# A change to a kernel

A Trainium2 kernel in raw Bass. Each change is traced through the code before it is run; then its result is given, and at the end why.

## The inputs

From the reference program:

~~~python
D_MODEL = 2048
BATCH = 1
SEQ = 256
DEPTH = 1
CTX_LEN = 256
GRID_W = 64
MIX_WIDTH = D_MODEL
MLSTM_HEAD_DIM = 128
MLSTM_HEADS = (MIX_WIDTH // 2) // MLSTM_HEAD_DIM
MLSTM_WIDTH = MLSTM_HEADS * MLSTM_HEAD_DIM
MLSTM_CHUNK = 128
DIFF_V_DIM = 128
DIFF_QK_DIM = DIFF_V_DIM // 2
DIFF_HEADS = (MIX_WIDTH - MLSTM_WIDTH) // DIFF_V_DIM
DIFF_WIDTH = DIFF_HEADS * DIFF_V_DIM
ROPE_FREQS = DIFF_QK_DIM // 4
ROPE_BASE = 10000.0
Q_BLOCK = 128
D_FF = 5632
CONV_W = 3
N_MOD = 6
EPS = 1e-6
OFF_MQ = 0
OFF_MK = MLSTM_WIDTH
OFF_MV = 2 * MLSTM_WIDTH
OFF_MO = 3 * MLSTM_WIDTH
OFF_MG = 4 * MLSTM_WIDTH
OFF_DQ = OFF_MG + 4 * MLSTM_HEADS
OFF_DK = OFF_DQ + DIFF_HEADS * 2 * DIFF_QK_DIM
OFF_DV = OFF_DK + DIFF_HEADS * 2 * DIFF_QK_DIM
IN_COLS = OFF_DV + DIFF_WIDTH
DEPTH_2 = 2
ROPE_THETA = 10000.0
GQA_HEADS = 8
GQA_KV_HEADS = 2
GQA_GROUP = GQA_HEADS // GQA_KV_HEADS
GQA_HEAD_DIM = 128
GQA_WIDTH = GQA_HEADS * GQA_HEAD_DIM
MLA_HEADS = 8
MLA_NOPE_DIM = 128
MLA_ROPE_DIM = 64
def setup_inputs(seed=0):
    out = dict(first_inputs(seed))
    for name, value in second_inputs(seed + 1).items():
        if name != "x":
            out[name + "_2"] = value
    return out
def setup_inputs(seed=0):
    import zlib
    import numpy as np
    out = dict(_drawn_inputs(seed))
    spreads = {}
    factors = {'g_pre_mix': 4.003,
     'g_post_mix': 3.4,
     'conv_qk_b': 8.0,
     'g_mlstm': 6.493,
     'lambda_q1': 8.0,
     'lambda_k1': 2.952,
     'lambda_q2': 2.944,
     'g_diff': 4.935,
     'g_pre_ffn': 2.818,
     'g_post_ffn': 3.78,
     'conv_ffn_b': 7.447,
     'ctx_2': 4.299,
     'b_ada_2': 8.0,
     'norm_g_2': 8.0,
     'q_gain_2': 8.0,
     'k_gain_2': 8.0,
     'cq_gain_2': 8.0,
     'ckv_gain_2': 8.0,
     'w_uq_2': 3.735,
     'final_g_2': 2.911}
    for name, (base, spread) in spreads.items():
        noise = np.random.default_rng([zlib.crc32(name.encode()), seed]).standard_normal(out[name].shape)
        drawn = base * np.exp(spread * noise) if base else spread * noise
        out[name] = __import__('jax').numpy.asarray(drawn.astype(out[name].dtype))
    for name, factor in factors.items():
        out[name] = (out[name] * factor).astype(out[name].dtype)
    return out
~~~

## The kernel

This version passes the check below. Parts that the changes do not touch are left out, as marked.

~~~python
import math
from contextlib import ExitStack
import numpy as np
import concourse.bass as bass
from concourse import mybir
F32 = mybir.dt.float32
F32R = mybir.dt.float32r
I32 = mybir.dt.int32
ACT = mybir.ActivationFunctionType
ALU = mybir.AluOpType
AX_X = mybir.AxisListType.X
P = 128
D = 2048
KT = D // P
LAT_TILES = (0, 1)
ALL_TILES = (0, 1, 2, 3)
CTX_TILES = (2, 3)
TOK = 4 * P
HEADS = 8
# ... lines 20 to 28 left out
RAW_SLOTS = 7
SPLIT_SLOTS = 4
MOD_COLS = 3
MOD_ROWS = 32 * MOD_COLS + 1
# ... lines 33 to 37 left out
TURN_AFTER = 2
LEAD = 4
LAM_INIT = 0.8 - 0.6 * math.exp(-0.0)
C_IDENT, C_TRIU, C_TRIL = 0, 128, 256
# ... lines 42 to 67 left out
        for at, n in ((C_GROPE, 32), (C_MROPE, 16)):
# ... lines 69 to 76 left out
class Group:
    def __init__(self, kind, w, ktiles, col, width, tiles, lhs, act, dve, pe=None, pool=None, store=None):
        self.kind, self.w, self.ktiles, self.col, self.width = kind, w, ktiles, col, width
        self.tiles, self.lhs = tiles, lhs
        self.act, self.dve, self.pe, self.pool, self.store = act, dve, pe, pool, store
        self.n_units = ktiles if kind == "F" else (ktiles + UNIT_K - 1) // UNIT_K
        self.units = []
        self.slots = []
        self.fmas = []
        self.both, self.fma, self.prefill = 0, None, None
        self.w_row, self.turn_rows, self.copy_rows = None, None, None
        self.turn_at = 0
        self.late = False
        self.rows = None
        self.fill_at = 0
        self.init_at = 0
        self.bank = 0
        self.number = None
        self.leave_after = LEAVE_AFTER
        self.leave_units = None
# ... lines 97 to 102 stand in the diff
        self.plains = {}
        self.banks_from = None
        self.sums_from = None
def leave_step(steps, at, g):
# ... lines 107 to 110 left out
class Phase:
    def __init__(self, steps, side, first, then, hooks):
        self.steps = steps
        self.hooks = hooks
# ... lines 115 to 118 left out
        self.early = 0
        self.ready = None
# ... lines 121 to 130 left out
        for at, (g, j) in enumerate(steps):
            if j == g.n_units - 1:
                turn = g.turn_at if g.kind == "F" else min(at + TURN_AFTER, end)
                leave = min(turn + SUM_LEAVE_AFTER, end) if g.kind == "F" else leave_step(steps, at, g)
# ... lines 135 to 141 stand in the diff
                    self.row_leaves.setdefault(leave, []).append(g)
                if g.store is not None:
                    self.stores.setdefault(min(leave + 1, end), []).append(g)
                if g.prefill is not None:
                    self.prefills.setdefault(g.fill_at, []).append(g)
            if j == 0 and g.pool is not None:
                self.inits.setdefault(g.init_at if g.kind == "F" else at, []).append(g)
def build(nc, A):
    ctx = ExitStack()
    with ctx:
        def sem(name):
            return ctx.enter_context(nc.semaphore(name))
        BASE = 16512
        KB = 1024
        S0 = BASE
        R0 = S0 + 14144
        H0 = R0 + 64 * KB
        W0 = H0 + 64 * KB
        SPARE = W0 + 64 * KB
        def place(name, shape, at, dt=F32):
            return nc.alloc_sbuf_tensor_at(name, shape, dt, offset=at)
        bank = ctx.enter_context(nc.psum_tensor("bank", [P, 8 * 512], F32))
        banks = [bank[:, 512 * i:512 * i + 512] for i in range(8)]
        at = [S0]
        def small(name, cols, dt=F32, rows=P):
# ... lines 167 to 170 left out
        vecT = small("vecT", 608)
# ... lines 172 to 176 left out
        tiny = small("tiny", 128)
# ... lines 178 to 180 left out
        ident = cst[:, C_IDENT:C_IDENT + P]
# ... lines 182 to 186 left out
        modv = mod[:, :].rearrange("p (v k c) -> p v k c", v=12, k=KT)
# ... lines 188 to 193 left out
        unit_used = sem("unit_used")
        plain_used = sem("plain_used")
        evac_act = sem("evac_act")
        evac_dve = sem("evac_dve")
# ... lines 198 to 205 left out
        sum_evac = sem("sum_evac")
# ... lines 207 to 221 left out
        second_squared = sem("second_squared")
        norm_res = sem("norm_res")
        res_out = sem("res_out")
        fin_out = sem("fin_out")
# ... lines 226 to 232 stand in the diff
        pool_order = sem("pool_order")
        lat_rs = sem("lat_rs")
        lat_tr = sem("lat_tr")
        lat_hi = sem("lat_hi")
# ... lines 237 to 245 left out
        norm_scale = sem("norm_scale")
# ... lines 247 to 291 left out
        def chain(eng, who, ins):
            counts[who] += 1
            ins.then_inc(order[who], 1)
            eng.wait_ge(order[who], counts[who])
# ... lines 296 to 299 left out
        program = []
        stage_count = [0]
        def stage(early=None, ready=None, fill=0, joined=False, **engines):
            stage_count[0] += 1
            program.append(("stage", (early, ready, fill, joined), engines))
        counted = {"main": 0, "slot": 0, "unit": 0, "fma": 0, "sum": 0, "group": 0, "mod": 0, "plain": 0, "rows": 0}
# ... lines 306 to 405 left out
        def rsqrt(dve, ms, y, t, scale):
            rsqrt_start(dve, ms, y, t, scale)
            rsqrt_steps(dve, ms, y, t, 2)
        def head_norms(dve, parts, stats, scratch, after=None):
# ... lines 410 to 490 left out
        V_GMIX, V_GFFN, V_NORM = 64, 80, (96, 112)
# ... lines 492 to 533 left out
        stage(early={"act": s0_act_loads}, pool=s0_pool, pe=s0_pe, act=s0_act, dve=s0_dve)
        neg_lam = lam[:, 5:6]
        tc = {"pe": 5, "act": 3, "dve": 6, "pool": 0}
        def step(who, n=1):
# ... lines 538 to 547 left out
                    def pool(e, i=i, col=col):
                        if i >= 2:
                            e.wait_ge(mod_out, i - 1)
                        e.dma_start(mrow[i % 2][32 * MOD_COLS:MOD_ROWS, :], b[:, col:col + 512]).then_inc(bias_landed[i % 2], 16)
                    def act(e, g, i=i):
                        if i >= 2:
                            e.wait_ge(mod_out, i - 1)
                        e.activation(mrow[i % 2][0:32 * MOD_COLS, :], banks[g.bank][0:32 * MOD_COLS, :], ACT.Copy).then_inc(row_ready, 1)
# ... lines 556 to 578 left out
        def sum_groups(w, b, pair, blk, vec=None, both=0, row=None, gain=None):
# ... lines 580 to 695 left out
            def pool(e):
                e.wait_ge(rows_stored, 16 * need)
                for i in range(n):
                    e.dma_start(dst[:, i, :], gate_rows[row + i:row + i + 1, :].broadcast_to([P, D])).then_inc(gate_landed, 16)
            return pool
        fill = {}
        n_seen = {"k": KT, "sq": 1, "res": 0}
        def join_hooks(steps, parts):
            hooks = {"pe": {}, "act": {}, "dve": {}, "pool": {}}
            for who, at, what in parts(lambda g, j: steps.index((g, j))):
                hooks[who].setdefault(at, []).append(what)
            return hooks
        def norm_join(group0, X, nt, z, tmp, hi, lo, gain, v_shift, v_scale, pre, late, spin):
            kb = n_seen["k"]
            n_seen["k"] += KT
            b0 = 4 - 4 * (counted["main"] % 2)
# ... lines 712 to 714 left out
            def scale_dve(q):
# ... lines 716 to 722 left out
            def late_scale(e):
                late.dve(e, late)
                e.wait_ge(sum_evac, late.number + 1)
                sc = modv[:, v_scale]
                g = vecT[:, gain:gain + KT].unsqueeze(2).broadcast_to([P, KT, 2])
                e.scalar_tensor_tensor(sc, sc, 1.0, g, ALU.add, ALU.mult).then_inc(norm_scale, 1)
# ... lines 729 to 738 left out
            def turn_pe(q):
# ... lines 740 to 748 left out
            scales = n_seen["scale"] = n_seen.get("scale", 0) + 1
            def affine_act(q):
                def act(e):
                    e.wait_ge(norm_scale, scales)
                    for k in (2 * q, 2 * q + 1):
# ... lines 754 to 756 left out
                        for a, b, c in segs:
                            last = e.activation(tmp[:, k % 4, a:b], banks[b0 + k % 4][:, a:b], ACT.Identity,
                                                bias=modv[:, v_shift, k, c:c + 1], scale=modv[:, v_scale, k, c:c + 1])
# ... lines 760 to 762 left out
                def pool(e):
                    k = 2 * q + 1
                    e.wait_ge(norm_aff, kb + k + 1)
                    e.tensor_copy(hi[:, k, 0:w], tmp[:, k % 4, 0:w]).then_inc(norm_hi, 1)
                return pool
            def split_dve(q):
                def dve(e):
                    for k in (2 * q, 2 * q + 1):
                        if k % 2:
                            e.wait_ge(norm_hi, (kb + k + 1) // 2)
                        else:
                            e.wait_ge(norm_aff, kb + k + 1)
                            chain(e, "dve", e.tensor_copy(hi[:, k, 0:w], tmp[:, k % 4, 0:w]))
                        e.tensor_tensor(lo[:, k, 0:w], tmp[:, k % 4, 0:w], hi[:, k, 0:w].bitcast(F32),
                                        ALU.subtract).then_inc(norm_split, 1)
                return dve
            def hooks(steps):
                def parts(at):
# ... lines 781 to 784 left out
                    for q in range(KT // 2):
# ... lines 786 to 788 left out
                        yield "pool", later, cast_pool(q)
                        yield "dve", later, split_dve(q)
                        if q + 2 < KT // 2:
                            yield "dve", later, scale_dve(q + 2)
                return join_hooks(steps, parts)
# ... lines 794 to 799 stand in the diff
            def pe(e, bank):
                e.wait_ge(lat_lo, n - 1)
                for t in range(len(tiles)):
                    mm = e.transpose(bank[:, P * t:P * t + P], X[:, t, P * k:P * k + P], ident)
                mm.then_inc(lat_tr, 1)
            def act(e, bank):
                e.wait_ge(lat_tr, n)
                e.activation(hi[:, k, 0:w], bank[:, 0:w], ACT.Copy, scale=vecT[:, scale + k:scale + k + 1]).then_inc(lat_hi, 1)
            def dve(e, bank):
                e.wait_ge(lat_hi, n)
                e.scalar_tensor_tensor(lo[:, k, 0:w], bank[:, 0:w], vecT[:, scale + k:scale + k + 1],
                                       hi[:, k, 0:w].bitcast(F32), ALU.mult, ALU.subtract).then_inc(lat_lo, 1)
            return pe, act, dve
        def rows_piece(X, hi, lo):
            n = n_seen["lat"] = n_seen.get("lat", 0) + 1
            def pe(e, bank):
                e.wait_ge(lat_lo, n - 1)
                for t in range(4):
                    mm = e.transpose(bank[:, P * t:P * t + P], X[:, t, :], ident)
                mm.then_inc(lat_tr, 1)
            def act(e, bank):
                e.wait_ge(lat_tr, n)
                e.activation(hi[:, :], bank[:, :], ACT.Copy).then_inc(lat_hi, 1)
            def dve(e, bank):
                e.wait_ge(lat_hi, n)
                e.tensor_tensor(lo[:, :], bank[:, :], hi[:, :].bitcast(F32), ALU.subtract).then_inc(lat_lo, 1)
            return pe, act, dve
        def turn_join(group0, X, tiles, hi, lo, order, held=0, more=None):
            base = n_seen.setdefault("cat", 0)
            n_seen["cat"] += KT
            nt = len(tiles)
            b0 = 4 - 4 * (counted["main"] % 2)
            w = P * nt
            def turn_pe(q):
# ... lines 834 to 845 left out
                def act(e):
                    for i in (2 * q, 2 * q + 1):
                        e.wait_ge(cat_tr, base + i + 1)
                        e.activation(hi[:, 2 * order[q] + i % 2, 0:w], banks[b0 + i % 4][:, 0:w], ACT.Copy).then_inc(cat_hi_done, 1)
# ... lines 850 to 858 left out
            def hooks(steps):
                def parts(at):
# ... lines 861 to 868 left out
            def ready(e, k):
                e.wait_ge(cat_lo_done, base + k + 1)
            def turned(e):
# ... lines 872 to 874 left out
            def act(e, g):
                for j, t in enumerate(g.tiles):
                    if j % 2 == 0:
                        last = e.activation(dst(t), banks[g.bank + j][:, 0:g.width], func)
                last.then_inc(evac_act, 1)
            return act
        def dve_copies(dst):
            def dve(e, g):
                for j, t in enumerate(g.tiles):
                    if j % 2 == 1:
                        last = e.tensor_copy(dst(t), banks[g.bank + j][:, 0:g.width])
                last.then_inc(evac_dve, 1)
# ... lines 887 to 890 left out
            def act(e, g):
                for j, t in enumerate(g.tiles):
                    last = e.activation(dst(t), banks[g.bank + j][:, 0:g.width], ACT.Copy)
                last.then_inc(evac_act, 1)
            def dve(e, g):
                e.sem_inc(evac_dve, 1)
            return Group("A", w, ktiles, col, width, tiles, lhs, act, dve)
        a_items, a_heads, a_kheads = [0], [0], [0]
        def attention(nheads, qtiles, key_tiles, comps, scale, q_of, k_of, v_of, out_of, bufs, group=1, pool=None, extra={}, ahead=0, probs_free=None):
# ... lines 900 to 1063 left out
            def pe(e, h):
                if h > 0:
                    e.wait_ge(a_qcopy, hb + h)
                for n in range(nq):
                    mm = e.transpose(q_bank[:, P * n:P * n + P], qr_of(h, n), ident)
                mm.then_inc(a_prep, 1)
# ... lines 1070 to 1136 left out
        def layer_attention(entry, qtiles, keys_of, queries, v_of, out_of, bufs, gates, gate_col, gates_out, extra={}, ahead=0, probs_free=None):
# ... lines 1138 to 1287 left out
        sums_l1 = [sum_groups(w_ada[1], b_ada[1:2, :], 1, blk, vec=9 + blk, both=1) for blk in range(2)]
# ... lines 1289 to 1295 left out
        QK = KT // 4
# ... lines 1297 to 1307 left out
            def dve(e):
                e.tensor_scalar(x1[:, t, :], x1[:, t, :], tiny[:, 56 + t:57 + t], None, ALU.mult).then_inc(norm_x, 1)
# ... lines 1310 to 1322 left out
            def act(e):
                e.wait_ge(norm_tr, k + 1)
                e.activation(xT[:, k, :], banks[2 + k % XB][:, :], ACT.Copy).then_inc(norm_copy[0], 1)
            return act
        def start_copy_dve(k):
            def dve(e):
                e.wait_ge(norm_tr, k + 1)
                e.tensor_copy(xT[:, k, :], banks[2 + k % XB][:, :]).then_inc(norm_copy[1], 1)
            return dve
        def start_scales(q):
            def dve(e):
                sc = modv[:, 1, QK * q:QK * q + QK, :]
                g = vecT[:, V_GMIX + QK * q:V_GMIX + QK * q + QK].unsqueeze(2).broadcast_to([P, QK, 2])
                e.wait_ge(mod_evac_dve, 2 * q + 2)
                e.scalar_tensor_tensor(sc, sc, 1.0, g, ALU.add, ALU.mult).then_inc(norm_mod, 1)
# ... lines 1338 to 1351 left out
            def pool(e):
                e.wait_ge(norm_aff, k + 1)
                e.tensor_copy(hT_hi[:, k, :], tmp1[:, k % 4, :]).then_inc(norm_hi, 1)
# ... lines 1355 to 1366 left out
            def pe(e):
                e.wait_ge(norm_split, k + 2)
# ... lines 1369 to 1377 left out
        gs = []
# ... lines 1379 to 1412 left out
        units = [unit for m in mods for unit in whole(m)]
# ... lines 1414 to 1424 left out
        hooks = {"pe": {}, "act": {}, "dve": {}, "pool": {}}
# ... lines 1426 to 1431 left out
        for at, k0, k1 in ((9, 0, 6), (12, 6, 12), (15, 12, 16)):
# ... lines 1433 to 1458 left out
        at = len(start) + 8
# ... lines 1460 to 1465 left out
        dq0.bank, dk0.bank = 2, 4
# ... lines 1467 to 1513 left out
            def act(e, g):
                ap(e, g)
                e.wait_ge(conv_in, 4 * n + 4)
                e.sem_inc(evac_act, 1)
# ... lines 1518 to 1544 left out
            def act(e, g):
                for j in (0, 2):
                    last = e.activation(mv[:, j, 4 * q:4 * q + 4, 0:HD],
                                        banks[g.bank + j][:, :].rearrange("p (h d) -> p h d", d=HD), ACT.Copy)
                last.then_inc(evac_act, 1)
            def dve(e, g):
                for j in (1, 3):
                    last = e.tensor_copy(mv[:, j, 4 * q:4 * q + 4, 0:HD],
                                         banks[g.bank + j][:, :].rearrange("p (h d) -> p h d", d=HD))
                last.then_inc(evac_dve, 1)
            return Group("A", w_in, KT, 2048 + 512 * q, 512, ALL_TILES, lhs1, act, dve)
        def act_only(dst, func):
            def act(e, g):
                for j, t in enumerate(g.tiles):
                    last = e.activation(dst(t), banks[g.bank + j][:, 0:g.width], func)
                last.then_inc(evac_act, 1)
            def dve(e, g):
                e.wait_ge(unit_used, g.units[-1] + 1)
                e.sem_inc(evac_dve, 1)
# ... lines 1564 to 1655 left out
            def dve(e):
                e.tensor_tensor(f[:, :, sh:P], a_[:, :, sh:P], a_[:, :, 0:P - sh], ALU.max)
                e.tensor_copy(f[:, :, 0:sh], a_[:, :, 0:sh])
                e.tensor_tensor(b[:, :, 0:P - sh], b_[:, :, 0:P - sh], b_[:, :, sh:P], ALU.max)
                chain(e, "dve", e.tensor_copy(b[:, :, P - sh:P], b_[:, :, P - sh:P]))
# ... lines 1661 to 1725 left out
            def pe(e):
                e.wait_ge(t_dve, g_dve + n)
# ... lines 1728 to 1942 left out
        stage(fill=SPLIT_SLOTS, pe=m_pe, act=m_act, pool=m_pool, dve=m_dve)
# ... lines 1944 to 1957 left out
            def pool(e):
                aux_dmas(e, [(X[:, 0:2, :], x_src.rearrange("(t p) d -> p t d", p=P))])
                gate_load(gate, row, 1, stored)(e)
# ... lines 1961 to 1980 left out
        def residual(last_group, u, X, out, junk, need, ctx_done=None):
# ... lines 1982 to 2010 left out
            def pool(e):
                e.wait_ge(norm_res, rb + 4)
                aux_dmas(e, [(x_spill.rearrange("(t p) d -> p t d", p=P), out[:, 0:2, :])])
# ... lines 2014 to 2050 left out
            def act(e, g):
                e.activation(out[:, 0, :], banks[g.bank][:, :], ACT.Copy).then_inc(evac_act, 1)
            def dve(e, g):
                e.tensor_copy(out[:, 1, :], banks[g.bank + 1][:, :]).then_inc(evac_dve, 1)
# ... lines 2055 to 2110 left out
        gs = []
# ... lines 2112 to 2132 left out
        def res2(e):
            e.wait_ge(prods, FF_TILES // 4)
            e.wait_ge(unit_used, gs_up[-1].units[-1] + 1)
# ... lines 2136 to 2138 left out
        def ctx_load(e):
            e.wait_ge(unit_used, gs_down[3].units[ctx_free - 1] + 1)
            e.dma_start(X3[:, 2:4, :], A["ctx_2"][0].rearrange("(t p) d -> p t d", p=P)).then_inc(ctx2_landed, 16)
        def ctx_squares(t):
            def act(e):
                e.wait_ge(ctx2_landed, 16)
                b = gs_down[3].bank
                for i in range(4):
                    chain(e, "act", e.activation(banks[b + 2 + i % 2][:, :], X3[:, 2 + t, 512 * i:512 * i + 512], ACT.Square,
                                                 accum_out=tiny[:, 12 + 4 * t + i:13 + 4 * t + i]))
                e.sem_inc(ctx_sq, 1)
# ... lines 2150 to 2153 left out
        def down_hooks(steps):
            def parts(at):
                yield "pool", at(gs_down[3], ctx_free), ctx_load
                yield "act", at(gs_down[3], ctx_free + 7), ctx_squares(0)
                yield "act", at(gs_down[3], ctx_free + 9), ctx_squares(1)
            return join_hooks(steps, parts)
        sums_l0[1][1].late = True
        gemms(gs_down, sums_l0[1], lead=12, tail=12, first=res2, hooks=down_hooks, ready=ready_prods, prev=gs_up[-2:], fill=3)
# ... lines 2162 to 2167 stand in the diff
            qt = LAT_TILES if last else ALL_TILES
            nq = len(qt)
            hi = place(tag + "_hT_hi", [P, KT, TOK], RA, F32R)
            lo = place(tag + "_hT_lo", [P, KT, TOK], RA + 32 * KB, F32R)
            tmp = place(tag + "_tmp", [P, 4, TOK], RB + 40 * KB)
# ... lines 2173 to 2189 left out
            def squares(e, g, stat, parts):
                n = len(g.tiles)
                for j in list(range(0, n, 2)) + list(range(1, n, 2)):
                    if j == 1:
                        e.wait_ge(evac_dve, g.number + 1)
# ... lines 2195 to 2218 left out
            gs = [Group("A", w, KT, 1024, 512, ALL_TILES, lhs, kv_act, kv_dve)]
# ... lines 2220 to 2226 left out
            for i, (c, dcol) in enumerate(((1536, 0), (2048, 512), (3648, 1024), (4160, 1536))):
                n = n_gst[0]
                n_gst[0] += 1
                def g_act(e, g, i=i, n=n):
# ... lines 2231 to 2234 left out
                    x_.then_inc(evac_act, 1)
                def g_dve(e, g):
                    e.wait_ge(unit_used, g.units[-1] + 1)
                    e.sem_inc(evac_dve, 1)
                def g_pool(e, g, n=n, dcol=dcol):
                    e.wait_ge(evac_act, g.number + 1)
# ... lines 2241 to 2251 left out
            def pre_pool(e):
                aux_dmas(e, [(qg[:, :], A["q_gain_2"][l:l + 1, :].broadcast_to([P, HD])),
                             (kg[:, :], A["k_gain_2"][l:l + 1, :].broadcast_to([P, HD]))])
            q_group, kr_group = gs[2], gs[5]
# ... lines 2256 to 2263 stand in the diff
                e.wait_ge(evac_act, q_group.number + 1)
                e.wait_ge(aux_landed, need)
                rsqrt_start(e, ms_h, y_h, t_h, 1.0 / HD)
            def heads_rsqrt_rest(e):
                rsqrt_steps(e, ms_h, y_h, t_h, 2)
            def heads_scale(heads, gain):
                def dve(e):
                    for x, y in heads:
                        last = e.scalar_tensor_tensor(x, x, y, gain, ALU.mult, ALU.mult)
                    chain(e, "dve", last)
# ... lines 2274 to 2277 left out
            def kr_rope(e):
                e.wait_ge(evac_act, kr_group.number + 1)
# ... lines 2280 to 2283 left out
            def lat_rsqrt(e):
                e.wait_ge(evac_act, kr_group.number + 1)
                chain(e, "dve", e.tensor_tensor(ms_l[:, nq:nl], ms_l[:, nq:nl], ckv_rest, ALU.add))
                rsqrt_start(e, ms_l, y_l, t_l, 1.0 / 512)
            def lat_rsqrt_rest(e):
                rsqrt_steps(e, ms_l, y_l, t_l, 2)
                e.sem_inc(lat_rs, 1)
# ... lines 2291 to 2300 left out
            def in_hooks(steps):
# ... lines 2302 to 2314 left out
                hook(hooks, "dve", main_units(steps, 3 + (2 * n if last else n), q_group), lambda e: e.sem_inc(heads_done, 1))
# ... lines 2316 to 2319 left out
                    hook(hooks, "act", main_units(steps, 3 + i // 2, kr_group), lat_scale(i, i + 2))
                hook(hooks, "act", len(steps), lat_done)
                return hooks
            n_gst_now = n_gst[0]
            def gates_stored(e):
# ... lines 2325 to 2331 stand in the diff
            pieces += [turn_piece(ckv, ALL_TILES, k_, ckT_hi, ckT_lo, V_CKV[l]) for k_ in range(4)]
            pieces.append(rows_piece(ckv_kr[:, :, 512:640], kr_hi, kr_lo))
            FIRST = 6 if last else 0
            keys_of = lambda t: ALL_TILES if t in LAT_TILES else CTX_TILES
            gates = place(tag + "_gates", [P, 2, nq, HD], R0 + 4 * KB * (RAW_SLOTS + 2 * SPLIT_SLOTS))
# ... lines 2337 to 2346 left out
            def first_head_pe(e):
                e.wait_ge(heads_done, n_heads)
                e.wait_ge(evac_act, in_before.number + 1)
                e.wait_ge(evac_dve, in_before.number + 1)
# ... lines 2351 to 2354 left out
            def first_head_dve(e):
                e.wait_ge(unit_used, in_last.units[-1] + 1)
# ... lines 2357 to 2377 left out
                def act(e, g):
                    for j in range(4):
                        last = e.activation(qn[:, h0 + j, :], banks[g.bank + j][:, 0:P * nq], ACT.Copy, scale=mla_scale)
                    last.then_inc(evac_act, 1)
                def dve(e, g):
                    e.sem_inc(evac_dve, 1)
# ... lines 2384 to 2395 left out
                def dve(e, g):
                    e.sem_inc(evac_dve, 1)
# ... lines 2398 to 2421 left out
            gs = [q_nope(0), q_nope(4), q_rope(), k_nope(0), k_nope(4), v_part(0, proj), v_part(4, proj)]
# ... lines 2423 to 2427 left out
            def qr_hooks(steps):
                hooks = {"pe": {}, "act": {}, "dve": {}, "pool": {}}
                parts = []
# ... lines 2431 to 2466 left out
            gate = place(tag + "_gate", [P, 1 if last else 2, D], RA + 32 * KB)
            n_gate = 1 if last else 2
            load_gate = gate_load(gate, 4 if last else 2, n_gate, rows_l1 if last else rows_l0)
            Xr = place(tag + "_Xr", [P, nq, D], RA)
            yt = place(tag + "_yt", [P, 512], RA + 48 * KB)
# ... lines 2472 to 2481 left out
            rj = place(tag + "_rj", [P, 512], RA + 52 * KB)
            zf = place("fin_z", [P, 2, D], RA + 16 * KB) if last else None
            FIN = 1280
            n_res = n_seen.setdefault("out", 0)
            n_seen["out"] += 4 * nq
            def res_act(i):
                def act(e, g):
                    for j, t in enumerate(g.tiles):
                        e.wait_ge(res_out, n_res + nq * i + j + 1)
                        chain(e, "act", e.activation(rj[:, :], Xr[:, t, 512 * i:512 * i + 512], ACT.Square,
                                                     accum_out=tiny[:, 4 * t + i:4 * t + i + 1]))
                    e.sem_inc(evac_act, 1)
                return act
            def res_dve(i):
                def dve(e, g):
# ... lines 2497 to 2500 left out
                    for j, t in enumerate(g.tiles):
                        chain(e, "dve", e.tensor_tensor(yt[:, :], banks[g.bank + j][:, :], gate[:, t // 2, c], ALU.mult))
                        e.tensor_tensor(Xr[:, t, c], Xr[:, t, c], yt[:, :], ALU.add).then_inc(res_out, 1)
                        e.wait_ge(res_out, n_res + nq * i + j + 1)
                    e.sem_inc(evac_dve, 1)
                return dve
            def last_act(e, g):
                for t in LAT_TILES:
                    e.wait_ge(res_out, n_res + 7 + t)
                    e.activation(rj[:, :], Xr[:, t, 1536:2048], ACT.Square, accum_out=tiny[:, 4 * t + 3:4 * t + 4]).then_inc(fin_sq, 1)
                    e.wait_ge(fin_out, t + 1)
                    c = slice(0 if t == 0 else FIN, 2048)
                    e.activation(zf[:, t, c], zf[:, t, c], ACT.Copy, scale=tiny[:, 56 + t:57 + t]).then_inc(fin_act_out, 1)
            def last_dve(e, g):
# ... lines 2515 to 2521 stand in the diff
                    e.tensor_tensor(Xr[:, t, c], Xr[:, t, c], yt[:, :], ALU.add).then_inc(res_out, 1)
                    e.wait_ge(res_out, n_res + 7 + t)
                    chain(e, "dve", e.tensor_tensor(zf[:, t, c], Xr[:, t, c], fg_[:, c], ALU.mult))
                    e.wait_ge(fin_sq, t + 1)
# ... lines 2526 to 2528 left out
                    e.sem_inc(fin_out, 1)
                e.tensor_scalar(zf[:, 1, 0:FIN], zf[:, 1, 0:FIN], tiny[:, 57:58], None, ALU.mult).then_inc(fin_dve_out, 1)
            def final(i):
                def dve(e):
                    c = slice(512 * i, 512 * i + 512)
                    for t in LAT_TILES:
                        x_ = e.tensor_tensor(zf[:, t, c], Xr[:, t, c], fg_[:, c], ALU.mult)
                    chain(e, "dve", x_)
                return dve
# ... lines 2538 to 2556 stand in the diff
                aux_total(1)
# ... lines 2558 to 2564 stand in the diff
                    hook(hooks, "dve", main_units(steps, 2, gs[i]), final(i))
                return hooks
            gemms(gs, [], lead=6, hooks=fin_hooks, ready=ready_cat)
            return zf, FIN
        n_gst = [0]
        fg_ = place("fin_g", [P, D], H0 + 40 * KB)
        Xr, pre3, prev3 = layer(0, H0, W0, X3, pre2, gs_down[2:4], sums_l0[1][1])
# ... lines 2572 to 2578 left out
        def split_and_leave(e, who, phase, split, leave, side=None):
# ... lines 2580 to 2601 left out
        def barrier(e, who, n, wait=True):
# ... lines 2603 to 2608 left out
        def walk(e, who, do_gemms, split=None):
            n_bar = 0
            pending = False
            for at, (kind, how, what) in enumerate(program):
# ... lines 2613 to 2615 left out
                else:
                    early, ready, ahead, joined = how
# ... lines 2618 to 2637 left out
        def _(sp):
            for phase in [what for kind, _, what in program if kind == "gemms"]:
                for g, j in phase.steps:
# ... lines 2641 to 2645 left out
                    if s >= RAW_SLOTS:
                        freed, count = slot_free[s - RAW_SLOTS]
# ... lines 2648 to 2694 left out
        def dve_split(e, g, j):
# ... lines 2696 to 2743 left out
        def pe_unit(e, g, j, ready=None, tiles=None):
# ... lines 2745 to 2749 left out
            hi, lo = slot(w_hi[u % SPLIT_SLOTS], g.width), slot(w_lo[u % SPLIT_SLOTS], g.width)
            for kk in range(UNIT_K):
# ... lines 2752 to 2765 left out
                else:
                    xh, xl = g.lhs
                    n = P * len(g.tiles)
                    for q in range((g.width + P - 1) // P):
                        m = min(P, g.width)
                        o = banks[g.bank + q][0:m, 0:n]
                        c = slice(P * q, P * q + m)
# ... lines 2773 to 2786 stand in the diff
                if (g, j) in phase.needs:
                    phase.needs[g, j](e)
                if j == 0 and g.sums_from is not None:
                    e.wait_ge(sum_evac, g.sums_from.number + 1)
                if j == 0 and g.banks_from is not None:
                    before = g.banks_from
                    if before.kind == "M":
                        e.wait_ge(row_ready, before.number + 1)
                        if g.kind != "M":
                            e.wait_ge(mod_evac_dve, before.number + 1)
                    else:
                        e.wait_ge(evac_act, before.number + 1)
                        e.wait_ge(evac_dve, before.number + 1)
# ... lines 2800 to 2805 stand in the diff
                hooks = phase.hooks.get("pe", {})
                held = []
                for at, (g, j) in enumerate(phase.steps + [(None, 0)]):
                    for m in phase.turns.get(at, []):
# ... lines 2810 to 2849 left out
~~~

## The check

Each version is built for the chip and then run in the instruction-level simulator with its race detector on. The run must end, and the outputs must be finite and agree with the reference within bounds. A version can fail by a data race, a semaphore race, a deadlock, NaN or inf, wrong values, a read of memory that it has not written, or a refusal by the build. The simulator fills memory that was never written with NaN and refuses most reads of bytes that still belong to an earlier tile.

## Change 1, to the kernel above

~~~diff
--- before.py
+++ after.py
@@ -97,6 +97,13 @@
         self.later = []
         self.order = list(range(self.n_units))
         self.tail = 0
+        self.head = 0
+        self.sets = ()
+        self.tail_pieces = {}
+        self.head_pieces = {}
+        self.head_ready = None
+        self.set_base = 0
+        self.turn_in_tail = False
         self.pick = None
         self.landed = []
         self.plain = set()
@@ -135,7 +142,7 @@
                 for who in () if g.late else ("act", "dve"):
                     at_ = at + {"act": 2, "dve": 4}[who] if g.kind == "M" else min(leave + 1, end) if g.rows is not None else leave
                     self.leaves[who].setdefault(at_, []).append(g)
-                if g.pe is not None:
+                if g.pe is not None and not g.turn_in_tail:
                     self.turns.setdefault(turn, []).append(g)
                 if g.rows is not None:
                     self.row_turns.setdefault(min(turn + 1, end), []).append(g)
@@ -226,7 +233,14 @@
         out_landed = sem("out_landed")
         fin_dve_out = sem("fin_dve_out")
         fin_act_out = sem("fin_act_out")
-        first_tile_out = sem("first_tile_out")
+        set_out = sem("set_out")
+        set_rows = {"dve": sem("set_rows_dve"), "act": sem("set_rows_act")}
+        set_tr = sem("set_tr")
+        set_aff = sem("set_aff")
+        set_hi = sem("set_hi")
+        set_split = sem("set_split")
+        set_sq = sem("set_sq")
+        set_rs = sem("set_rs")
         fin_sq = sem("fin_sq")
         act_order = sem("act_order")
         dve_order = sem("dve_order")
@@ -794,6 +808,101 @@
             def ready(e, k):
                 e.wait_ge(norm_split, kb + k + 1)
             return hooks, ready
+        def norm_sets(group0, X, sets, nt, bufs, ring, tmp, hi, lo, gain, v_shift, v_scale, late, bank_at, head=4):
+            n = n_seen.setdefault("set", {"k": 0, "dve": 0, "act": 0})
+            scales = n_seen["scale"] = n_seen.get("scale", 0) + 1
+            kb = n["k"]
+            b0 = 4 - 4 * (counted["main"] % 2)
+            items = [(q, s) for s in range(len(sets)) for q in range(head)] + [(q, None) for q in range(head, KT // 2)]
+            n["k"] += 2 * len(items)
+            spots, zs, makers = [], [], []
+            for i, (q, s) in enumerate(items):
+                if s is None:
+                    spots.append([(b0 + (2 * (q % 2) + 2 + kk) % 4, 0) for kk in range(2)])
+                    zs.append(ring[q % 2])
+                else:
+                    b = bank_at[s][q % len(bank_at[s])]
+                    spots.append([(b, P * len(sets[s]) * kk) for kk in range(2)])
+                    zs.append(bufs[i % len(bufs)])
+                who = "act" if s is not None and q >= 2 else "dve"
+                n[who] += 1
+                makers.append((who, n[who]))
+            def tiles_of(i):
+                s = items[i][1]
+                return sets[s] if s is not None else tuple(range(nt))
+            def cols(i):
+                t = tiles_of(i)
+                return slice(P * t[0], P * t[-1] + P)
+            def z_made(e, i):
+                q = items[i][0]
+                who, count = makers[i]
+                for m in range(i):
+                    if zs[m] is zs[i]:
+                        earlier = m
+                        e.wait_ge(set_tr, kb + 2 * earlier + 2) if m == max(a for a in range(i) if zs[a] is zs[i]) else None
+                for n_, t in enumerate(tiles_of(i)):
+                    rows = X[:, t, 2 * P * q:2 * P * q + 2 * P]
+                    if who == "dve":
+                        last = e.tensor_scalar(zs[i][:, n_, :], rows, tiny[:, 56 + t:57 + t], None, ALU.mult)
+                    else:
+                        last = e.activation(zs[i][:, n_, :], rows, ACT.Copy, scale=tiny[:, 56 + t:57 + t])
+                last.then_inc(set_rows[who], 1)
+            def turn_pe(i):
+                def pe(e):
+                    who, count = makers[i]
+                    e.wait_ge(set_rows[who], count)
+                    for kk in range(2):
+                        b, c = spots[i][kk]
+                        users = [2 * m + k2 for m in range(i) for k2 in range(2) if spots[m][k2][0] == b]
+                        if users:
+                            e.wait_ge(set_aff, kb + users[-1] + 1)
+                        for n_ in range(len(tiles_of(i))):
+                            mm = e.transpose(banks[b][:, c + P * n_:c + P * n_ + P], zs[i][:, n_, P * kk:P * kk + P], ident)
+                        mm.then_inc(set_tr, 1)
+                return pe
+            def affine(e, i):
+                q = items[i][0]
+                e.wait_ge(norm_scale, scales)
+                for kk in range(2):
+                    p, k = 2 * i + kk, 2 * q + kk
+                    b, c = spots[i][kk]
+                    e.wait_ge(set_tr, kb + p + 1)
+                    if p >= 4:
+                        e.wait_ge(set_split, kb + p - 3)
+                    tiles = tiles_of(i)
+                    for pair in range(2):
+                        mine = [t for t in tiles if t // 2 == pair]
+                        if mine:
+                            at = c + P * tiles.index(mine[0])
+                            last = e.activation(tmp[:, p % 4, P * mine[0]:P * mine[-1] + P], banks[b][:, at:at + P * len(mine)], ACT.Identity,
+                                                bias=modv[:, v_shift, k, pair:pair + 1], scale=modv[:, v_scale, k, pair:pair + 1])
+                    last.then_inc(set_aff, 1)
+            def cast(e, i):
+                p, k = 2 * i + 1, 2 * items[i][0] + 1
+                e.wait_ge(set_aff, kb + p + 1)
+                e.tensor_copy(hi[:, k, cols(i)], tmp[:, p % 4, cols(i)]).then_inc(set_hi, 1)
+            def split(e, i):
+                for kk in range(2):
+                    p, k = 2 * i + kk, 2 * items[i][0] + kk
+                    if kk:
+                        e.wait_ge(set_hi, kb // 2 + i + 1)
+                    else:
+                        e.wait_ge(set_aff, kb + p + 1)
+                        chain(e, "dve", e.tensor_copy(hi[:, k, cols(i)], tmp[:, p % 4, cols(i)]))
+                    e.tensor_tensor(lo[:, k, cols(i)], tmp[:, p % 4, cols(i)], hi[:, k, cols(i)].bitcast(F32),
+                                    ALU.subtract).then_inc(set_split, 1)
+            def late_scale(e):
+                late.dve(e, late)
+                e.wait_ge(sum_evac, late.number + 1)
+                sc = modv[:, v_scale]
+                g = vecT[:, gain:gain + KT].unsqueeze(2).broadcast_to([P, KT, 2])
+                e.scalar_tensor_tensor(sc, sc, 1.0, g, ALU.add, ALU.mult).then_inc(norm_scale, 1)
+            def ready(e, k, s=None):
+                i = items.index((k // 2, s if k < 2 * head else None))
+                e.wait_ge(set_split, kb + 2 * i + k % 2 + 1)
+            def turned_to(e, i):
+                e.wait_ge(set_tr, kb + 2 * i + 2)
+            return dict(z=z_made, turn=turn_pe, affine=affine, cast=cast, split=split, late_scale=late_scale, ready=ready, turned=turned_to)
         def turn_piece(X, tiles, k, hi, lo, scale):
             n = n_seen["lat"] = n_seen.get("lat", 0) + 1
             w = P * len(tiles)
@@ -2162,6 +2271,104 @@
         junk4 = place("l0_junk", [P, 1024], W0 + 32 * KB)
         pre2 = residual(gs_down[3], y2, X2, X3, junk4, need2, ctx_done)
         SQ, SK = 1024, 256
+        between = {}
+        def between_layers(group0, X, done, pre_pool, tmp, hi, lo, late):
+            out_group, gate, yt, junk, res = done["group"], done["gate"], done["yt"], done["junk"], done["base"]
+            sets = out_group.sets
+            b = out_group.bank
+            bufs = [place(f"l1_zs{i}", [P, 2, 2 * P], H0 + (56 + 2 * i) * KB) for i in range(3)]
+            ring = [place(f"l1_zr{i}", [P, 4, 2 * P], H0 + (48 + 4 * i) * KB) for i in range(2)]
+            N = norm_sets(group0, X, sets, 4, bufs, ring, tmp, hi, lo, V_NORM[1], 9, 10, late,
+                          [(b + 2, b + 3), (b, b + 1)])
+            z, turn, affine, cast, split = (N[what] for what in ("z", "turn", "affine", "cast", "split"))
+            c = slice(1536, 2048)
+            def residual_dve(e, s):
+                for n, t in enumerate(sets[s]):
+                    chain(e, "dve", e.tensor_tensor(yt[:, :], banks[b + t][:, :], gate[:, t // 2, c], ALU.mult))
+                    e.tensor_tensor(X[:, t, c], X[:, t, c], yt[:, :], ALU.add).then_inc(res_out, 1)
+                    e.wait_ge(res_out, res + 2 * s + n + 1)
+            def squares_act(e, s):
+                for n, t in enumerate(sets[s]):
+                    e.wait_ge(res_out, res + 2 * s + n + 1)
+                    chain(e, "act", e.activation(junk[:, :], X[:, t, c], ACT.Square, accum_out=tiny[:, 4 * t + 3:4 * t + 4]))
+                e.sem_inc(set_sq, 1)
+            def scale_dve(e, s):
+                t0, n = sets[s][0], len(sets[s])
+                e.wait_ge(set_sq, s + 1)
+                chain(e, "dve", e.reduce_sum(tiny[:, 112 + t0:112 + t0 + n], tiny[:, 4 * t0:4 * t0 + 4 * n].rearrange("p (t i) -> p t i", i=4), AX_X))
+                rsqrt(e, tiny[:, 112 + t0:112 + t0 + n], tiny[:, 56 + t0:56 + t0 + n], tiny[:, 64 + t0:64 + t0 + n], 1.0 / D)
+                e.sem_inc(set_rs, 1)
+            def dve(e, g):
+                e.wait_ge(set_out, 1)
+                residual_dve(e, 0)
+                N["late_scale"](e)
+                scale_dve(e, 0)
+                z(e, 0)
+                dve_split(e, group0, 0)
+                z(e, 1)
+                split(e, 0)
+                dve_split(e, group0, 1)
+                split(e, 1)
+                dve_split(e, group0, 2)
+                e.wait_ge(unit_used, out_group.units[-1] + 1)
+                residual_dve(e, 1)
+                e.sem_inc(evac_dve, 1)
+                split(e, 2)
+                dve_split(e, group0, 3)
+                split(e, 3)
+                scale_dve(e, 1)
+                z(e, 4)
+                z(e, 5)
+                split(e, 4)
+                split(e, 5)
+            def act(e, g):
+                squares_act(e, 0)
+                act_split(e, group0, 0)
+                act_split(e, group0, 1)
+                e.wait_ge(set_rs, 1)
+                z(e, 2)
+                affine(e, 0)
+                z(e, 3)
+                act_split(e, group0, 2)
+                affine(e, 1)
+                act_split(e, group0, 3)
+                affine(e, 2)
+                squares_act(e, 1)
+                e.sem_inc(evac_act, 1)
+                affine(e, 3)
+                e.wait_ge(set_rs, 2)
+                affine(e, 4)
+                z(e, 6)
+                affine(e, 5)
+                z(e, 7)
+            def pool(e):
+                for i in range(4):
+                    cast(e, i)
+                done["spill"](e)
+                cast(e, 4)
+                cast(e, 5)
+            between["act"], between["dve"] = act, dve
+            out_group.tail_pieces[1, 7] = [turn(0)]
+            group0.head, group0.sets, group0.head_ready = 4, sets, N["ready"]
+            group0.head_pieces.update({(0, 0): [turn(1)], (0, 1): [turn(2)], (0, 2): [turn(3)], (1, 0): [turn(4), turn(5)],
+                                       (1, 1): [turn(6)], (1, 2): [turn(7)], (1, 3): [turn(8)]})
+            def gains_pool(e):
+                N["turned"](e, 7)
+                pre_pool(e)
+            def hooks(steps):
+                def parts(at):
+                    yield "pool", 0, pool
+                    for n in range(6):
+                        if n < 3:
+                            yield "pe", at(group0, 4 + n), turn(9 + n)
+                        yield "act", at(group0, 4 + n) if n < 4 else at(group0, 7) + n - 3, lambda e, n=n: affine(e, 6 + n)
+                        yield "pool", at(group0, 4 + n) if n < 4 else at(group0, 7) + n - 3, lambda e, n=n: cast(e, 6 + n)
+                        if n < 4:
+                            yield "dve", at(group0, 4 + n), lambda e, n=n: z(e, 8 + n)
+                        yield "dve", at(group0, 4 + n) if n < 4 else at(group0, 7) + n - 3, lambda e, n=n: split(e, 6 + n)
+                    yield "pool", at(group0, 7) + 2, gains_pool
+                return join_hooks(steps, parts)
+            return hooks, N["ready"]
         def layer(l, RA, RB, X, pre_norm, prev, late):
             last = l == 1
             tag = f"l{l}"
@@ -2256,8 +2463,11 @@
             def norm_pool(e):
                 pre_norm["pool"](e)
                 pre_pool(e)
-            join, ready_norm = norm_join(gs[0], X, 4, z, tmp, hi, lo, V_NORM[l], 6 + 3 * l, 7 + 3 * l,
-                                         dict(pre_norm, pool=norm_pool), late, 4 if last else 7)
+            if last:
+                join, ready_norm = between_layers(gs[0], X, pre_norm, pre_pool, tmp, hi, lo, late)
+            else:
+                join, ready_norm = norm_join(gs[0], X, 4, z, tmp, hi, lo, V_NORM[l], 6 + 3 * l, 7 + 3 * l,
+                                             dict(pre_norm, pool=norm_pool), late, 7)
             rs_now = n_seen["rs"] = n_seen.get("rs", 0) + 1
             scaled_now = n_seen["scaled"] = n_seen.get("scaled", 0) + nl
             def heads_rsqrt(e):
@@ -2325,7 +2535,9 @@
                 e.wait_ge(g_stored[0], 16 * (n_gst_now // 2))
             gemms(gs, sums_g0 + sums_l1[0] if not last else sums_g1, then=gates_stored,
                   hosts=None if last else [(5, 15), (24, 19), (45, 14), (63, 12)],
-                  hooks=in_hooks, ready=ready_norm, prev=prev, fill=3, late=late)
+                  hooks=in_hooks, ready=ready_norm, prev=prev, fill=0 if last else 3, late=late)
+            if last:
+                program[-1][2].early = gs[0].head
             kr_hi = place(tag + "_kr_hi", [P, TOK], RB + 60 * KB, F32R)
             kr_lo = place(tag + "_kr_lo", [P, TOK], RB + 62 * KB, F32R)
             pieces = [turn_piece(cq, qt, k_, cqT_hi, cqT_lo, V_CQ[l]) for k_ in range(4)]
@@ -2515,7 +2727,7 @@
                 c = slice(1536, 2048)
                 for t in LAT_TILES:
                     if t == 0:
-                        e.wait_ge(first_tile_out, 1)
+                        e.wait_ge(set_out, g.set_base + 1)
                     else:
                         e.wait_ge(unit_used, g.units[-1] + 1)
                     chain(e, "dve", e.tensor_tensor(yt[:, :], banks[g.bank + t][:, :], gate[:, 0, c], ALU.mult))
@@ -2538,19 +2750,18 @@
             gs = [Group("A", A["w_out_2"][l], KT, 512 * i, 512, qt, (c_hi, c_lo), last_act if last and i == 3 else res_act(i),
                         last_dve if last and i == 3 else res_dve(i)) for i in range(4)]
             if last:
-                gs[3].tail = SPLIT_SLOTS
-            out_group = gs[3]
+                gs[3].tail, gs[3].sets, gs[3].set_base = SPLIT_SLOTS, ((0,), (1,)), 1
+            else:
+                gs[3].tail, gs[3].sets = SPLIT_SLOTS, (CTX_TILES, LAT_TILES)
+                gs[3].act = lambda e, g: between["act"](e, g)
+                gs[3].dve = lambda e, g: between["dve"](e, g)
             def loads_at(at):
                 yield "pool", at(gs[0], 7) + 1, res_pool
             join, ready_cat, turned = turn_join(gs[0], o, qt, c_hi, c_lo, list(range(8)), more=loads_at)
-            def sums_in(e, meanwhile=None):
-                if meanwhile is not None:
-                    meanwhile(e)
-                e.wait_ge(evac_act, out_group.number + 1)
-                chain(e, "dve", e.reduce_sum(tiny[:, 112:112 + nq], tiny[:, 0:4 * nq].rearrange("p (t i) -> p t i", i=4), AX_X))
-                rsqrt(e, tiny[:, 112:112 + nq], tiny[:, 56:56 + nq], tiny[:, 64:64 + nq], 1.0 / D)
             if not last:
                 sums_l1[1][1].late = True
+                sums_l1[1][1].turn_in_tail = True
+                gs[3].tail_pieces[1, 4] = [lambda e: sums_l1[1][1].pe(e, sums_l1[1][1])]
                 for g in gs[0:3]:
                     g.leave_units = 3
                 gemms(gs, sums_l1[1], hosts=[(2, 12), (18, 13)], hooks=join, ready=ready_cat)
@@ -2558,7 +2769,8 @@
                 def spill(e):
                     e.wait_ge(res_out, n_res + 4 * nq)
                     aux_dmas(e, [(x_spill.rearrange("(t p) d -> p t d", p=P), Xr[:, 0:2, :])])
-                return Xr, dict(act=lambda e: None, dve=sums_in, pool=spill), gs[2:4]
+                out = dict(group=gs[3], gate=gate, yt=yt, junk=rj, base=n_res + 3 * nq, spill=spill)
+                return Xr, out, gs[2:4]
             def fin_hooks(steps):
                 hooks = join(steps)
                 for i in range(3):
@@ -2773,14 +2985,22 @@
                         e.matmul(o, hi[:, kk, c], xh[:, k, 0:n], start=first, stop=False)
                         e.matmul(o, hi[:, kk, c], xl[:, k, 0:n], start=False, stop=False)
                         mm = e.matmul(o, lo[:, kk, c], xh[:, k, 0:n], start=False, stop=last)
-            if tiles is None or g.tiles[-1] in tiles:
+            if tiles is None or tiles == g.sets[-1]:
                 mm.then_inc(unit_used, 1)
             elif j == g.n_units - 1:
-                mm.then_inc(first_tile_out, 1)
+                mm.then_inc(set_out, 1)
         def pe_tail(e, g):
-            for t in g.tiles:
+            for s, tiles in enumerate(g.sets):
                 for j in range(g.n_units - g.tail, g.n_units):
-                    pe_unit(e, g, j, tiles=(t,))
+                    for piece in g.tail_pieces.get((s, j), ()):
+                        piece(e)
+                    pe_unit(e, g, j, tiles=tiles)
+        def pe_head(e, g):
+            for s, tiles in enumerate(g.sets):
+                for j in range(g.head):
+                    for piece in g.head_pieces.get((s, j), ()):
+                        piece(e)
+                    pe_unit(e, g, j, lambda e, k, s=s: g.head_ready(e, k, s), tiles)
         @block.tensor
         def _(pe):
             def run(e, phase, g, j):
@@ -2800,6 +3020,10 @@
                 if g.tail and j >= g.n_units - g.tail:
                     if j == g.n_units - 1:
                         pe_tail(e, g)
+                    return
+                if j < g.head:
+                    if j == g.head - 1:
+                        pe_head(e, g)
                     return
                 pe_unit(e, g, j, phase.ready if g is phase.steps[0][0] else None)
             def do(e, phase):
~~~

### Trace

1. The diff, in order.
- `Group` gains `head`, `sets`, `tail_pieces`, `head_pieces`, `head_ready`, `set_base`, `turn_in_tail`.
- `Phase` leaves out of `turns` a group with `turn_in_tail`.
- `first_tile_out` becomes `set_out`; semaphores `set_rows` (two), `set_tr`, `set_aff`, `set_hi`, `set_split`, `set_sq`, `set_rs` are new.
- `norm_sets` is new: z rows, PE transposes into PSUM, ACT affine into `tmp`, Pool cast, DVE split into `hi`/`lo`.
- `between_layers` is new: buffers at H0+48..62 KB, banks `b`..`b+3`, and the engine orders.
- Layer 1 uses it in place of `norm_join`; `fill` becomes 0 and `early` 4.
- `last_dve` waits `set_base + 1`; layer 0's last output group gets tail 4 and two sets; the late sum's turn moves into the tail.
- `pe_unit`, `pe_tail`, `pe_head` and `run` work by sets.

2. Items. With `head=4` and sets (2,3),(0,1): items 0..3 are q 0..3 of the context set, 4..7 are q 0..3 of the latent set, 8..11 are q 4..7 whole. Makers: DVE makes 0,1,4,5,8..11 and ACT makes 2,3,6,7. DVE calls z0,z1,z4,z5, and the hooks z8..z11; ACT calls z2,z3,z6,z7. Both sequences match the `count` values.

3. Do `set_tr`, `set_aff`, `set_hi` and `set_split` rise in item order? PE issues turn 0 in the tail, 1..8 in the head, 9..11 in hooks. Affine, cast and split run 0..5 in the bodies and 6..11 in hooks. With `kb=0`, item i's halves are counts 2i+1 and 2i+2 everywhere. Each semaphore has one incrementing engine, so there is no ambiguity.

4. Is a z buffer overwritten early? Item 3 reuses item 0's, and `z_made` waits `set_tr` 2; item 5 reuses item 2's and waits 6; item 7 reuses item 4's and waits 10; item 10 reuses ring 0 and waits 18. The `max(...)` expression selects the newest earlier user, so these close.

5. SBUF overlaps. Layer 0's `Xr` is H0..32 KB, `gate` 32..48, `yt` 48..50, `rj` 52..54. Layer 1's region arguments are left out. If its RB is H0, as the buffer names suggest, `tmp` at 40..48 covers `gate[:, 1]`. That row serves tiles 2 and 3, consumed in `residual_dve(e, 0)` before z0, hence before affine 0. Ring 0 covers `yt`, but z8 follows `residual_dve(e, 1)` on DVE with its `res_out` wait. Ring 1 covers `rj`; z9 follows the wait on `set_sq` 2. The placement of `c_hi` and `c_lo` is left out and carries no finding.

6. Can the tail stop? Set 0 runs units 4..7 and increments `set_out`. Set 1 runs unit 4 after the late turn, then 5, 6, then turn 0, then 7. DVE reaches z0 after residual 0, the late scale and `scale_dve(e, 0)`, which needs only `squares_act(e, 0)`; ACT does that first. ACT's splits 0 and 1 need output units 4 and 5, finished before turn 0. ACT split 2 needs unit 6, also before it. No cycle here.

7. Can the head stop? Unit (0,0) needs split 0 and weight split 0. Turn 2 needs `set_aff` 2; turn 3 needs 4. Affine 1 needs turn 1, issued before unit (0,0). Residual 1 needs output unit 7, before the head. Turns 4 and 5 wait for z4 and z5, which follow residual 1, so banks `b` and `b+1` have been read by then. Unit (1,2) needs split 6, a DVE hook at group0 unit 4; turn 8 needs z8 there too; unit (1,3) needs split 7 at unit 5. With four split slots, weights 4 and 5 need units 0 and 1, done in (1,0) and (1,1). The walk's exact split lead is left out, so no deadlock is established.

8. Later items: unit 4 needs split 8 at step 6; z10 there needs turn 8. Split 9 is after z11, which needs turn 9. Turn 10 waits `set_aff` 17 and 18. These progress in the same way. `ready` gives item 8 for k=8 and item 11 for k=15.

9. Set counts and accumulation. Each tile has its own bank, so running units 0..3 for tiles 2,3 and then 0,1 starts each bank separately. Only the last set raises `unit_used`; head unit 3 is not `n_units - 1`, so `set_out` is raised only by tails: 1 in layer 0, 2 in layer 1, matching `set_base` 1. `res_out` is base 12 plus 1..4, ending at 16 for the spill.

10. PSUM placement. For set items, `spots.append([(b, P * len(sets[s]) * kk) for kk in range(2)])` puts both halves in one bank. Item 0: half 0 is columns 0..255 of bank b+2, half 1 columns 256..511 of that bank. PE transposes two tiles of half 0, then `mm.then_inc(set_tr, 1)`, and goes on at once to half 1. The only waits are `if users: e.wait_ge(set_aff, ...)`, where `users` ranges over `m in range(i)`. For item 0 the list is empty, and item i's own half 0 is never in it.

11. Is ACT kept out until half 1 is written? `affine(e, 0)` at kk=0 does `e.wait_ge(set_tr, kb + p + 1)`, a wait for 1, then reads `banks[b][:, 0:256]` over 128 partitions. Half 1's completion is count 2, waited only in the next trip. So PE's write of columns 256..511 and ACT's read of columns 0..255 of bank b+2 have nothing ordering them. The Trainium skill's PSUM page states that a TensorE write and a ScalarE read of one bank and quadrant at once raise a collision even at disjoint columns, and that guarding goes by bank and quadrant.

12. Does some other wait hide it? For item 0, ACT waits `set_rs` 1 and runs z2 before affine 0. Turn 0 depends on z0, issued after `set_rs`, so ACT may already stand at the `set_tr` wait. Its wake on count 1 falls while the half 1 transposes are being issued. Items 1..7 have the same gap: item 4 in bank b reads at count 9 while PE fills to count 10. Items 8..11 use separate banks per half and do not have it.

13. Weighing: a bank conflict between PE and ACT in items 0..7 is the finding. The columns are disjoint, so values would survive a check by bytes alone; that is the main doubt. The left-out walk and the placement of the old tensors are lesser doubts. The forecast is a data race of the PSUM bank kind, met first at `affine(e, 0)`.

Verdict before the run: it fails with a data race (chance of passing: 42 in 100).

### Result

The version failed with a data race.

~~~text
PsumBankConflict: PSUM bank conflict (core 0): Activation READ(bank) and the earlier PE WRITE(bank) both use PSUM bank 6, partitions 0-31, and nothing orders them: the earlier instruction is PE instruction #10911 and engine Activation is only synchronized with PE instructions through #10909.
Prior Instruction I-26818 :  PE Matmult out=[dt.float32@bank_set+3456:[[4096, 128], [1, 128]]] in=[dt.float32@cst_49_set:[[1156, 128], [1, 128]], dt.float32@l1_zs0_215_set+384:[[512, 128], [1, 128]]] start_tensor_calc=True stop_tensor_calc=True is_transpose=True tile_size=(128, 128) tile_position=(0, 0)  update:S[set_tr]++1
Current Instruction I-5906 : ACT Activation wait:S[set_tr]>=1 out=[dt.float32@l1_tmp_197_set+256:[[2048, 128], [1, 256]]] in=[dt.float32@bank_set+3072:[[4096, 128], [1, 256]], dt.float32@mod_51_set+289:[[384, 128], [1, 1]], dt.float32@mod_51_set+321:[[384, 128], [1, 1]], 0] func=ActivationFunctionType.Identity  update:S[set_aff]++1
~~~

## Trying a fix

Step 11 found it: bank 6 is `b+2`, PE #10909 ends half 0 (`set_tr` 1), and #10911 ends half 1 (column 3456 = 3072 + 384). A repair can make ACT count both halves wherever they share a bank, items 0..7, so the wait in `affine` suffices.

~~~diff
--- before.py
+++ after.py
@@ -867,5 +867,5 @@
                     p, k = 2 * i + kk, 2 * q + kk
                     b, c = spots[i][kk]
-                    e.wait_ge(set_tr, kb + p + 1)
+                    e.wait_ge(set_tr, kb + (p + 1 if items[i][1] is None else 2 * i + 2))
                     if p >= 4:
                         e.wait_ge(set_split, kb + p - 3)
~~~

ACT now reads a shared bank only after both halves are written; PE's next write there already waits for the earlier item's last `set_aff`. Items 8..11 keep their per-half wait on separate banks. No cycle is added: `turn(i)` issues both halves without waiting for `affine(i)`. The risk is a later fault that the first one hid, a stop in the left-out split lead or a byte race in the reused buffers. Passing looks likely. Chance of passing: 77 in 100.

The patched version passed the check.

The run confirms, in the simulator and not on a chip, that waiting for both halves ends the conflict, and that neither the split lead nor the reused buffers, both resting on left-out lines, brings a further failure. The patch cures the fault. It gives up ACT's start on half 0 while PE writes half 1 of items 0..7, the overlap that was itself the conflict; both halves stay packed in one bank.

## Why change 1 failed

The deciding rule is the Trainium skill's PSUM page: two engines must be kept apart by bank and quadrant, not by address. The path that layer 1 used before, `norm_join`, read chunk `k` from `banks[b0 + k % 4]`, so neighbouring chunks had separate banks. Its waits on the transposes stand in left-out lines.

On a chip (not run), where the accesses overlap, the page gives `PSUM_COLLISION`, status 1004 and mostly wrong data for the reader, even at disjoint columns.

The trace in hindsight. The forecast of the trace was right; steps 10 and 11 decided it. Recounted, item 4's counts 9 and 10, the buffer waits 2, 6, 10 and 18, `set_aff` 17 and 18, and `res_out` ending at 16 hold. Step 3 is wrong in its "everywhere": `cast` raises `set_hi` once per item, so item i's count there is i + 1, and that is what `split` waits for. The forecast did not turn on it. Steps 5 and 7 rested on left-out lines: layer 1's region arguments, the placement of `c_hi` and `c_lo`, and the walk's split lead. The result settles step 13's doubt: the check goes by bank, so disjoint columns did not save the version. The patched version keeps those buffer places and engine orders, so in the simulator neither the overlaps nor a deadlock stopped it. The trace named no second fault, and the run of the patched version showed none.

To carry over. When a change packs several transposes into one PSUM bank and signals each part separately, check that each write to that bank and quadrant is ordered before or after the read, whichever columns it touches. The same goes for any two accesses by different engines to one bank and quadrant, reads included.
